# A change to a kernel

A Trainium2 kernel in raw Bass. Each change is traced through the code before it is run; then its result is given, and at the end why.

## The inputs

From the reference program:

~~~python
D_MODEL = 1024
BATCH = 1
SEQ = 512
DEPTH = 2
NSA_HEADS = 8
NSA_GROUPS = 2
NSA_HPG = NSA_HEADS // NSA_GROUPS
NSA_DK = 64
NSA_DV = 64
CMP_BLOCK = 32
CMP_STRIDE = 16
SLC_BLOCK = 64
N_SELECT = 16
WINDOW = 512
MLA_HEADS = 8
MLA_NOPE = 64
MLA_ROPE = 32
MLA_V = 64
MLA_Q_RANK = 384
MLA_KV_RANK = 256
ROPE_THETA = 10000.0
D_FF = 2816
N_MOD = 9
Q_BLOCK = 128
NORM_EPS = 1e-6
IN_SPLITS = (
    NSA_HEADS * NSA_DK,
    NSA_GROUPS * NSA_DK,
    NSA_GROUPS * NSA_DV,
    NSA_GROUPS * NSA_DK,
    NSA_GROUPS * NSA_DV,
    NSA_GROUPS * NSA_DK,
    NSA_GROUPS * NSA_DV,
    3 * NSA_HEADS,
    MLA_Q_RANK,
    MLA_KV_RANK,
    MLA_ROPE,
    2 * D_MODEL,
)
IN_TOTAL = sum(IN_SPLITS)
DEPTH_2 = 1
N_BRANCH = 4
BRANCH_WIDTH = 512
ML_HEADS = 4
ML_DK = 128
ML_DV = 128
FX_HEADS = 4
FX_DH = 128
LRU_WIDTH = 512
LRU_BLOCKS = 8
LRU_BLOCK = 64
CONV_WIDTH = 4
LRU_C = 8.0
GLA_HEADS = 4
GLA_DK = 64
GLA_DV = 128
GLA_RANK = 16
GLA_TAU = 16.0
D_FF_2 = 4 * D_MODEL
CHUNK = 64
def setup_inputs(seed=0):
    out = dict(first_inputs(seed))
    for name, value in second_inputs(seed + 1).items():
        if name != "x":
            out[name + "_2"] = value
    return out
def setup_inputs(seed=0):
    import zlib
    import numpy as np
    out = dict(_drawn_inputs(seed))
    spreads = {}
    factors = {'mla_q_norm': 8.0, 'mla_kv_norm': 3.878, 'fx_qnorm_g_2': 2.933, 'fx_knorm_g_2': 2.751}
    for name, (base, spread) in spreads.items():
        noise = np.random.default_rng([zlib.crc32(name.encode()), seed]).standard_normal(out[name].shape)
        drawn = base * np.exp(spread * noise) if base else spread * noise
        out[name] = __import__('jax').numpy.asarray(drawn.astype(out[name].dtype))
    for name, factor in factors.items():
        out[name] = (out[name] * factor).astype(out[name].dtype)
    return out
~~~

## The kernel

This version passes the check below. Parts that the changes do not touch are left out, as marked.

~~~python
S = 512
DM = 1024
FF1 = 22
FF2 = 32
NRAW = 5
NW = 3
AHEAD = 2
CHUNK_FF = 11
MIX_ADA = 10
def chunks(n, step):
    return [(a, min(step, n - a)) for a in range(0, n, step)]
def plan():
# ... lines 13 to 21 left out
    def ffn(g, u, d, nf, ahead=False):
        for a, n in chunks(nf, CHUNK_FF):
            for j in range(a, a + n):
                if ahead and j < 4:
                    continue
# ... lines 27 to 123 left out
def columns():
    at, n = {}, 0
    for name, w in ([(f"{x}{l}", w) for l in range(2) for x, w in
                       (("bada", 72), ("qn", 3), ("kvn", 2), ("pek", 32), ("pev", 32))]
                    + [("fin", 8), ("n1", 8), ("n2", 8), ("bml", 13), ("bfx", 8), ("blru", 8), ("bgla", 8), ("bg", 32),
# ... lines 129 to 137 left out
    def up(self, *keys, frees=None):
        self.n += 1
        for k in keys + ((("free", frees),) if frees else ()):
            if self.counted:
                assert self.at[k] >= self.n, k
            else:
                self.at[k] = self.n
        return self.sem, 1
# ... lines 146 to 148 left out
    def now(self):
        return self.sem, self.n
# ... lines 151 to 155 left out
    def wait_ge(self, sem, n):
        if self.seen.get(sem.name, 0) < n:
            self.seen[sem.name] = n
            if self.eng is not None:
                self.eng.wait_ge(sem, n)
# ... lines 161 to 202 left out
def program(nc, A, OUT):
# ... lines 204 to 207 left out
    MUL, ADD, SUB, MAX, MIN = ALU.mult, ALU.add, ALU.subtract, ALU.max, ALU.min
    todo = plan()
    cols, ncol = columns()
    slot, before, split = {}, {}, [i for i, t in enumerate(todo) if t[5]]
# ... lines 212 to 228 left out
    acc = sb(top, "acc", [128, 512])
    tmp = [sb(top, f"tmp{i}", [128, 512]) for i in range(4)]
# ... lines 231 to 239 left out
    with ExitStack() as c:
# ... lines 241 to 243 left out
        with ExitStack() as c1:
# ... lines 245 to 256 left out
            with ExitStack() as c2:
# ... lines 258 to 260 left out
                mT = [sb(c2, f"mT{i}", [128, 512]) for i in range(3)] + [acc]
# ... lines 262 to 347 left out
    def sem(name):
        return top.enter_context(nc.semaphore(name))
# ... lines 350 to 354 left out
    s_pe, s_act, s_dve, s_pool = (Signal(sem(n)) for n in ("pe_done", "act_done", "dve_done", "pool_done"))
# ... lines 356 to 382 left out
    def tensor_engine(pe, TE):
# ... lines 384 to 463 left out
        def square_sums(st, o):
            pe.wait_ge(*s_pool["sq", st])
            quarter_sums(o, 0, acc, True, False)
            pe.wait_ge(*s_act["tail", st, 1])
            ins = quarter_sums(o, 0, tmp[1], False, True)
            if st == "s":
                pe.wait_ge(*s_pool["sq fin"])
                quarter_sums(o, 1, more, True, False)
                pe.wait_ge(*s_act["tail fin", 1])
# ... lines 473 to 528 left out
        def ffn(st, last=None, first=False):
# ... lines 530 to 549 left out
            for a0, n in chunks(nf, CHUNK_FF):
                for jj in range(a0, a0 + n):
                    if first and jj < 4:
                        continue
# ... lines 554 to 576 left out
        def mix(l):
# ... lines 578 to 621 left out
            def latent_sums(k0):
                if k0 == 3:
                    o = take(("q2", st))
                    pe.wait_ge(*s_pool["cq", st, 2])
                    quarter_sums(o, 0, acc)
# ... lines 627 to 629 left out
                if k0 == 6:
                    by_token(("ms2", st), acc, 2, s_act["sums", st])
# ... lines 632 to 640 left out
            for h in range(8):
                fm(("uq", st, h), f"uq{l}", 3, h, qh, ql, ("cq", st))
                if h == 2:
                    row(("rk", st), acc)
# ... lines 645 to 740 left out
        def head_norm(br, sq, c):
            fill(c, 4)
            o = take(("hq", br))
            for h in range(4):
                pe.wait_ge(*s_pool["hsq", br, h])
                ins = quarter_sums(o, h, sq(h))
            ins.then_inc(*s_pe.up(("ps", ("hq", br))))
            fill(c, 1)
            by_token(("hs", br), sq(0), 4, s_act["sums", br])
# ... lines 750 to 940 left out
            s_pe.mark(("end", "s"))
            ring[:] = [list(range(8)), 0]
        pe.wait_ge(*IDENT)
        o = take(("ms", "f10", 0))
        for k in range(4):
            pe.wait_ge(*s_dve["sq0 pair", k])
            ins = sums(o, 4 * k, uf(2 * k + 1))
        ins.then_inc(*s_pe.up(("ps", ("ms", "f10", 0))))
        spare = take(("spare", "f10"))
        keep_warm(spare, 1)
        row(("r", "f10"), tmp[3], True)
        keep_warm(spare, 2)
        for l in range(2):
            ffn(f"f1{l}", ("d", "f20", FF1 - CHUNK_FF, 7), l == 0)
            mix(l)
            ffn(f"f2{l}", ("wo", f"m{l}", 7))
        second()
        ffn("up", ("wo", "s", 7))
    def scalar_engine(act, SC):
        tiles = Tiles(todo)
        rounded = [0]
        def get(name, k0, c0, ahead=AHEAD):
            i = tiles.get(name, k0, c0)
            while rounded[0] <= min(i + ahead, len(todo) - 1):
                t = rounded[0]
                rounded[0] += 1
                if todo[t][5]:
                    n = todo[t][2] * todo[t][4]
                    act.wait_ge(*landed(t))
                    if before[t] is not None:
                        act.wait_ge(*s_pe["w", before[t]])
                    SC.activation(wh[slot[t]][:, 0:n], raw[t % NRAW][:, 0:n], ACT.Copy).then_inc(*s_hi.up(("hi", t)))
            return i
        def side(st):
            if tiles.side:
                n, g, k = tiles.side.pop(0)
                if st == "f20" and 8 * g + k == MIX_ADA:
                    act.wait_ge(*table("crow f20"))
                    SC.activation(crow[:], crow[:], ACT.Silu).then_inc(*s_act.up(("crow", st)))
                get(n, 8 * g + k, 0)
        def fm(name, nk, c, k0=0, st=None):
            for a, n in chunks(nk, 8):
                get(name, k0 + a, c * 128)
                side(st)
        def tm(name, nk, per):
            for k0, n in chunks(nk, per):
                get(name, k0, 0)
        def copy(g, dst, src, key, scale=1.0):
            act.wait_ge(*s_pe["ps", g])
            SC.activation(dst, src, ACT.Copy, scale=scale).then_inc(*s_act.up(key, frees=g))
        def apply(st, n, dst, shift=None, before_k=None):
            for k in range(n):
                if before_k:
                    before_k(k)
                act.wait_ge(*s_dve["ap", st, k])
                if shift is None:
                    SC.activation(dst[:, k, :], tmp[k % 4][:], ACT.Copy).then_inc(*s_act.up(("uh", st, k)))
                else:
                    SC.activation(dst[:, k, :], tmp[k % 4][:], ACT.Identity, bias=shift(k), scale=1.0).then_inc(*s_act.up(("uh", st, k)))
        def square(st, m, dst):
            act.wait_ge(*s_pool["sq", st, 5])
            for i in range(2):
                act.wait_ge(*s_dve["x", st, m, i])
                w = slice(256 * i, 256 * i + 256)
# ... lines 1005 to 1010 stand in the diff
        def first_two(st, names, row_copy):
            (n0, c0), (n1, c1) = names
            get(n0, 0, c0 * 128)
            if st == "s":
                act.wait_ge(*s_dve["fin mean"])
                SC.activation(lE[1][:, sl(0)], lE[1][:, sl(0)], ACT.Sqrt).then_inc(*s_act.up(("root", st)))
                SC.activation(lE[1][:, sl(1)], lE[1][:, sl(1)], ACT.Sqrt).then_inc(*s_act.up(("root", "final")))
            else:
                act.wait_ge(*s_pe["ps", ("ms", st)])
                SC.activation(tmp[2][:, sl(0)], bank(("ms", st))[:, 0:128], ACT.Sqrt, bias=small[:, 94:95], scale=1.0 / DM).then_inc(
                    *s_act.up(("root", st), frees=("ms", st)))
            act.wait_ge(*s_pe["ps", ("r", st)])
            SC.activation(fours(row_copy), row_of(st), ACT.Copy).then_inc(*s_act.up(("row", st), *row_freed(st)))
            if st in MOD:
                act.wait_ge(*s_pe["ps", ("shift", st)])
                SC.activation(tmp[3][0:32, 256:512], bank(("shift", st))[0:32, 0:256], ACT.Copy).then_inc(*s_act.up(("shift copied", st)))
            get(n1, 0, c1 * 128)
        def normed(st):
            for k in range(8):
                act.wait_ge(*s_dve["ap", st, k])
                act.wait_ge(*s_pe["first two", st, k])
                if st in MOD:
                    SC.activation(uh[:, k, :], tmp[k % 4][:], ACT.Identity, bias=mod[:, MOD[st] + k:MOD[st] + k + 1], scale=1.0).then_inc(*s_act.up(("uh", st, k)))
                else:
                    SC.activation(uh[:, k, :], tmp[k % 4][:], ACT.Copy).then_inc(*s_act.up(("uh", st, k)))
        def spread(st, dg, wait=None, at=32):
            act.wait_ge(*(wait or s_dve["rstd", st]))
            SC.activation(dg[:, 256:512].rearrange("p (b n) -> p b n", n=128), small[:, at + 2:at + 4].unsqueeze(2).broadcast_to([128, 2, 128]),
                          ACT.Copy).then_inc(*s_act.up(("spread", ("r", st), 1)))
        def ffn(st, after, first=False):
            _, g, u, d, nf = stages[st]
            tiles.side = list(ADA.get(st, []))
            for a0, n in chunks(nf, CHUNK_FF):
                for j in range(n):
                    jj = a0 + j
                    s = tmp[jj % 4]
                    if jj == 1 and u and not first:
                        get(g, 0, 128)
                    elif jj > (0 if u else 1) and not (first and jj < 4):
                        fm(g, 8, jj, 0, st)
                    if not u:
                        act.wait_ge(*s_dve["relu", st, jj])
                        SC.activation(s[:], s[:], ACT.Square).then_inc(*s_act.up(("square", st, jj)))
                        if a0:
                            act.wait_ge(*s_pe["ps", ("d", st, a0 - CHUNK_FF, 7)])
                        act.wait_ge(*s_act["square", st, jj])
                        SC.activation(fh[:, j, :], s[:], ACT.Copy).then_inc(*s_act.up(("hh", st, jj)))
                        continue
                    if jj or first:
                        act.wait_ge(*s_pe["ps", ("g", st, jj)])
                        if jj > 3:
                            act.wait_ge(*s_dve["h", st, jj - 4])
                        SC.activation(s[:], bank(("g", st, jj))[:], ACT.Silu).then_inc(*s_act.up(("gate", st, jj), frees=("g", st, jj)))
                    else:
                        act.wait_ge(*s_dve["scaled", st])
                        SC.activation(s[:], s[:], ACT.Silu, bias=small[:, 80:81]).then_inc(*s_act.up(("gate", st, jj)))
                    if jj == 1 and not first:
                        get(u, 0, 128)
                    elif jj and not (first and jj < 4):
                        fm(u, 8, jj, 0, st)
                    act.wait_ge(*s_dve["prod", st, jj])
                    if a0:
                        act.wait_ge(*s_pe["ps", ("d", st, a0 - CHUNK_FF, 7)])
                    SC.activation(fh[:, j, :], s[:], ACT.Copy).then_inc(*s_act.up(("hh", st, jj)))
                for m in range(8):
                    fm(d, n, m, a0, st)
                    if m == 5 and a0 + n == nf and after:
                        root_ready()
                    if a0 + n == nf and st == "f21":
                        act.wait_ge(*s_dve["x", after, m])
                        if m == 0:
                            SC.activation(more[:], x[:, 0, :], ACT.Square, scale=col("fin")).then_inc(*s_act.up(("fin", 0)))
                        elif m < 7:
                            if m > 2:
                                act.wait_ge(*s_pool["fin", m - 2])
# ... lines 1086 to 1091 stand in the diff
                act.wait_ge(*s_pool["fin", 5])
                for i in range(2):
                    w = slice(256 * i, 256 * i + 256)
                    SC.activation(tmp[3][:, w], x[:, 7, w], ACT.Square, scale=col("fin", 7)).then_inc(*s_act.up(("tail fin", i)))
            while tiles.side:
                side(st)
            s_act.mark(("end", st))
            if after:
                raw_high(after, 7)
            act.wait_ge(*s_pe["end", st])
            act.wait_ge(*s_dve["end", st])
            act.wait_ge(*s_pool["end", st])
        def exps(st, n, u, P, F):
            p = P[n % 4]
            L = 128 * u + 128
            act.wait_ge(*s_dve["s", (st, n)])
            SC.activation(p[:, 0:L], p[:, 0:L], ACT.Exp, bias=few(F, n, 0), scale=-1.0, accum_out=few(F, n, 1)).then_inc(*s_act.up(("e", (st, n))))
        def turned(st, n, u, T):
            L = 128 * u + 128
            act.wait_ge(*s_pe["ps", ("T", (st, n))])
            if n > 2:
                act.wait_ge(*s_pe["pv", (st, n - 3)])
            SC.activation(T[n % 3][:, 0:L], bank(("T", (st, n)))[:, 0:L], ACT.Copy).then_inc(*s_act.up(("pt", (st, n)), frees=("T", (st, n))))
        def mix(l):
            st = f"m{l}"
            for i in range(4):
                if i > 1:
                    fm(f"inA{l}", 8, i)
                    copy(("q", st, i), oA[:, i, :], bank(("q", st, i))[:], ("q", st, i), -0.125)
                else:
                    act.wait_ge(*s_dve["scaled", st, i])
                    SC.activation(oA[:, i, :], oA[:, i, :], ACT.Identity, bias=small[:, 80 + i:81 + i], scale=-0.125).then_inc(*s_act.up(("q", st, i)))
            tiles.side = list(ADA.get(st, []))
            fm(f"inA{l}", 8, 4, 0, st)
            fm(f"inA{l}", 8, 5, 0, st)
            for i in range(2):
                fm(f"inA{l}", 8, 6 + i, 0, st)
                copy(("kk", st, i), kk[:, i, :], bank(("kk", st, i))[:], ("kk", st))
            for j16 in range(2):
                for n in "kv":
                    get(f"c1{n}{l}", 0, j16 * 1024)
            act.wait_ge(*s_pool["z1", st])
            for g in range(2):
                act.wait_ge(*s_pe["ps", ("c1", st, g)])
                for i in range(2):
                    SC.activation(hv[32 * i:32 * i + 31, 64 * g:64 * g + 64], bank(("c1", st, g))[32 * i:32 * i + 31, 0:64], ACT.Gelu_apprx_tanh).then_inc(
                        *s_act.up(("hv", st), frees=("c1", st, g)))
            def down(i):
                fm(f"inB{l}", 8, i, 0, st)
                copy(("dn", st, i), cq[:, i, :] if i < 3 else ckv[:, i - 3, :], bank(("dn", st, i))[:], ("dn", st, i))
            down(0)
            down(1)
            get(f"c2{l}", 0, 0)
            down(2)
            act.wait_ge(*s_dve["pc", st])
            SC.activation(v31(pc), v31(pc), ACT.Exp, scale=-1.0).then_inc(*s_act.up(("pc", st)))
            down(3)
            down(4)
            for k0 in (0, 3, 6):
                get(f"inT{l}", k0, 0)
                if k0 == 0:
                    copy(("q2", st), acc[:, 0:256], bank(("q2", st))[:, 0:256], ("sums", st))
            for b in range(4):
                act.wait_ge(*s_pe["ps", (("inT", st), b)])
# ... lines 1156 to 1161 left out
            for h in range(8):
                fm(f"uq{l}", 3, h)
                if h == 4:
                    apply(("ckv", st), 2, ch)
                for h2 in {4: (1,), 5: (2, 3), 6: (4, 5), 7: (6, 7)}.get(h, ()):
                    act.wait_ge(*s_dve["mk0", st])
                    SC.activation(mk[64:128, h2, :], mk[64:128, 0, :], ACT.Copy).then_inc(*s_act.up(("mkr", st)))
            for i in range(4):
                fm(f"uk{l}", 2, i)
                copy(("uk", st, i), mk[0:64, 2 * i, :], bank(("uk", st, i))[0:64, :], ("mk", st))
            tm(f"uv{l}", 2, 2)
            for b in range(4):
                copy((("uv", st), b), mv[:, b, :], bank((("uv", st), b))[:], ("mv", st))
            act.wait_ge(*s_pe["latent", st])
            def gate(n):
                m, x_ = n // 2, "AB"[n % 2]
                act.wait_ge(*s_pe["ps", ("g" + x_, st, m)])
                SC.activation((sA if n % 2 == 0 else sB)[:, m, :], bank(("g" + x_, st, m))[:], ACT.Tanh, scale=0.5).then_inc(
                    *s_act.up(("g" + x_, st, m), frees=("g" + x_, st, m)))
            def round_exps(r, half):
                for n, kind, h, i, br, g in tiles_of(r)[2 * half:2 * half + 2]:
                    p, L = mP[n % 8], 128 * i + 128
                    act.wait_ge(*s_dve["s", (st, n)])
                    SC.activation(p[:, 0:L], p[:, 0:L], ACT.Exp, bias=two(n, 0), scale=-1.0, accum_out=two(n, 1)).then_inc(*s_act.up(("e", (st, n))))
            def round_turned(r, half):
                for n, kind, h, i, br, g in tiles_of(r)[2 * half:2 * half + 2]:
                    L = 128 * i + 128
                    act.wait_ge(*s_pe["ps", ("T", (st, n))])
                    if n > 3:
                        act.wait_ge(*s_pe["pv", (st, n - 4)])
                    SC.activation(mT[n % 4][:, 0:L], bank(("T", (st, n)))[:, 0:L], ACT.Copy).then_inc(*s_act.up(("pt", (st, n)), frees=("T", (st, n))))
            for r in range(len(rounds) + 2):
                if r >= 2:
                    kind, h, parts = rounds[r - 2]
                    if parts[1] == ((3, 0) if kind == "mla" else (3, 1)):
                        copy(("o", st, kind, h), (oA if kind == "nsa" else oB)[:, h, :], bank(("o", st, kind, h))[:], ("o", st, kind, h))
                if r >= 1:
                    for n, quarter in sum(slots[r - 1], []):
                        if quarter == 3:
                            gate(n)
                for half in range(2):
                    if 1 <= r <= len(rounds):
                        round_turned(r - 1, half)
                    if r < len(rounds):
                        round_exps(r, half)
                for n, quarter in sum(slots[r], []):
                    if quarter == 0:
                        get(f"g{'AB'[n % 2]}{l}", 0, 128 * (n // 2))
            s_act.mark(("attend", st))
            act.wait_ge(*s_pe["attend", st])
            act.wait_ge(*s_dve["attend", st])
            for kind, o, h in (("mla", oB, oBh), ("nsa", oA, oAh)):
                for k in range(4):
                    act.wait_ge(*s_act["o", st, kind, k])
                    SC.activation(h[:, k, :], o[:, k, :], ACT.Copy).then_inc(*s_act.up(("oh", st, kind, k)))
            gate(15)
            for m in range(8):
                fm(f"wb{l}", 4, m)
                fm(f"wa{l}", 4, m)
                act.wait_ge(*s_dve["ysum", st, m])
                SC.activation(yh[:, m, :], sA[:, m, :], ACT.Copy, scale=0.5).then_inc(*s_act.up(("yh", st, m)))
            for m in range(8):
                fm(f"wo{l}", 8, m)
                if m == 5:
# ... lines 1226 to 1231 stand in the diff
            act.wait_ge(*s_pe["end", st])
            act.wait_ge(*s_dve["end", st])
            act.wait_ge(*s_pool["end", st])
        def feature(g, name, i, dst, bias, key, func=ACT.Identity, scale=1.0):
            fm(name, 8, i)
            act.wait_ge(*s_pe["ps", g])
            SC.activation(dst, bank(g)[:], func, bias=bias, scale=scale).then_inc(*s_act.up(key, frees=g))
        def log_sigmoid(t, src, wait, key):
            act.wait_ge(*wait)
            SC.activation(t, src, ACT.Abs).then_inc(*s_act.up((key, "abs")))
            act.wait_ge(*s_act.now())
            SC.activation(t, t, ACT.Exp, scale=-1.0).then_inc(*s_act.up((key, "exp")))
            act.wait_ge(*s_act.now())
            SC.activation(t, t, ACT.Ln, bias=1.0).then_inc(*s_act.up((key, "ln")))
        def settle(c):
            for m in c.settled():
                g = ("zg", c.n, m)
                act.wait_ge(*s_pe["ps", g])
                if c.n:
                    act.wait_ge(*s_dve["merged", c.n - 1, m])
                i = 8 * c.n + m
                SC.activation(sg[:, m, :], bank(g)[:], ACT.Tanh, bias=bgh[:, i:i + 1], scale=0.5).then_inc(*s_act.up(g, frees=g))
        def step(c, n):
            for _ in range(n):
                if c.m < 8:
                    m, k = c.step()
                    if k == 0:
                        get("zg", 0, 128 * (8 * c.n + m))
        def fill(c, n=1):
            for _ in range(n):
                settle(c)
                step(c, 1)
        def tokens(name):
            tm(name, 8, 2)
        def head_norm(br, hs, sq, c):
            settle(c)
            step(c, 4)
            settle(c)
            copy(("hq", br), sq(0), bank(("hq", br))[:], ("sums", br))
            step(c, 4)
            step(c, -c.k % 4)
            settle(c)
            for h in range(4):
                act.wait_ge(*s_dve["hn", br, h])
                SC.activation(bh[:, h, :], hs[:, h, :], ACT.Copy).then_inc(*s_act.up(("yh", br, h)))
                if h == 1:
                    step(c, 4)
        def merge(n, c):
            settle(c)
            while c.m < 8:
                step(c, 4)
                settle(c)
            for m in range(8):
                fm(f"br{n}", 4, m)
                if n == 3:
                    act.wait_ge(*s_dve["merged", 3, m])
                    SC.activation(muh[:, m, :], merged[:, m, :], ACT.Copy, scale=0.5).then_inc(*s_act.up(("muh", m)))
        def barrier(sec):
            s_act.mark(("end", sec))
            act.wait_ge(*s_pe["end", sec])
            act.wait_ge(*s_dve["end", sec])
            act.wait_ge(*s_pool["end", sec])
        def final(k):
            act.wait_ge(*s_dve["u", "s", 7])
            SC.activation(x[:, k, :], x[:, k, :], ACT.Identity, bias=0.0, scale=col("fin", k)).then_inc(*s_act.up(("fx", k)))
        def second():
# ... lines 1298 to 1308 left out
            copy(("r1",), acc[:], bank(("r1",))[:], "rowcopy")
# ... lines 1310 to 1400 left out
                feature(("lr", i), "zlru", i, rR[:, i % 2, :], col("blru", i), ("xb", i))
            for i in range(4):
                feature(("lr", 4 + i), "zlru", 4 + i, rgy[:, i, :], col("blru", 4 + i), ("rgy", i), ACT.Gelu_apprx_tanh)
            c = Clock(2)
            for i in range(4):
                act.wait_ge(*s_pe["ps", ("ga", i)])
                act.wait_ge(*s_dve["rhb"])
                act.wait_ge(*s_dve["rxc", 3])
                SC.activation(rR[:, i, :], bank(("ga", i))[:], ACT.Tanh, bias=rhb[:, i:i + 1], scale=0.5).then_inc(*s_act.up(("rR", i), frees=("ga", i)))
                act.wait_ge(*s_pe["ps", ("gx", i)])
                SC.activation(rI[:, i, :], bank(("gx", i))[:], ACT.Tanh, bias=rhb[:, 4 + i:5 + i], scale=0.5).then_inc(*s_act.up(("rI", i), frees=("gx", i)))
                fill(c)
                act.wait_ge(*s_dve["rlog", i])
                SC.activation(rT[:, i, :], rR[:, i, :], ACT.Tanh, scale=-1.0).then_inc(*s_act.up(("rT", i)))
                SC.activation(rR[:, i, :], rR[:, i, :], ACT.Exp).then_inc(*s_act.up(("ra", i)))
                fill(c)
            fill(c, 4)
            for i in range(4):
                act.wait_ge(*s_dve["rT", i])
                SC.activation(rT[:, i, :], rT[:, i, :], ACT.Sqrt, scale=0.25).then_inc(*s_act.up(("rs", i)))
            for i in range(4):
                act.wait_ge(*s_dve["ry", i])
                SC.activation(bh[:, i, :], rxc[:, i, :], ACT.Copy).then_inc(*s_act.up(("yh", 2, i)))
                fill(c, 3)
            barrier("lr")
            merge(2, c)
            get("gwa", 0, 0)
            for j in range(2):
                act.wait_ge(*s_pe["ps", ("la", j)])
                SC.activation(ggg[:, 1 + j, :], bank(("la", j))[:], ACT.Identity, bias=col("gba", j)).then_inc(*s_act.up(("la", j), frees=("la", j)))
                log_sigmoid(gE[:, j, :], ggg[:, 1 + j, :], s_act["la", j], ("gls", j))
            for i in range(4):
                feature(("gl", i), "zgla", i, gqk[:, i, :], col("bgla", i), ("gqk", i))
            for i in range(2):
                bc, kd = ghs[:, i, :], ghs[:, 2 + i, :]
                act.wait_ge(*s_dve["bc", i])
                SC.activation(gdec[:, i, :].unsqueeze(2), b64(bc)[:, :, 63:64], ACT.Exp).then_inc(*s_act.up(("gdec", i)))
                act.wait_ge(*s_dve["kd raw", i])
                SC.activation(kd, kd, ACT.Exp).then_inc(*s_act.up(("kd", i)))
                SC.activation(gE[:, i, :], bc, ACT.Exp).then_inc(*s_act.up(("gE", i)))
                act.wait_ge(*s_dve["gq", i])
                SC.activation(gE[:, i, :], bc, ACT.Exp, scale=-1.0).then_inc(*s_act.up(("gEn", i)))
            for i in range(4):
                feature(("gl", 4 + i), "zgla", 4 + i, tmp[i][:], col("bgla", 4 + i), ("gs", i))
                act.wait_ge(*s_act.now())
                SC.activation(ggg[:, i, :], tmp[i][:], ACT.Tanh, scale=0.5).then_inc(*s_act.up(("gg", i)))
            tokens("zglaT")
            c = Clock(3)
            for i in range(2):
                act.wait_ge(*s_dve["gk", i])
                copy(("kT", i), gE[:, i, :], bank(("kT", i))[:], ("kdT", i))
            fill(c, 7)
            for h in range(4):
                copy(("go", h), ghs[:, h, :], bank(("go", h))[:], ("ghs", h))
                if h == 1:
                    fill(c, 2)
            head_norm(3, ghs, squared_gla, c)
            barrier("gl")
            merge(3, c)
            act.wait_ge(*s_pe["before merge", 3])
            for m in range(8):
                fm("wo2", 8, m)
                if m == 5:
                    root_ready()
# ... lines 1465 to 1470 stand in the diff
        for k in range(0, 8, 2):
            act.wait_ge(*s_x_at(k))
            SC.activation(uf(k), x[:, k, :], ACT.Square).then_inc(*s_act.up(("sq0", k)))
        act.wait_ge(*table("crow f10"))
        SC.activation(crow[:], crow[:], ACT.Silu).then_inc(*s_act.up(("crow", "f10")))
        spread("f10", tmp[3], s_pool["rstd", "f10"])
        q0 = MOD["f10"]
        def rest(k):
            if k == 1:
                act.wait_ge(*s_dve["ap", "f10", 0])
                copy(("r", "f10"), more[:], bank(("r", "f10"))[:], ("row", "f10"))
            for g in (1, 0):
                get("ada0", 8 * g + k, 0, 0)
            get("gu10", k, 0, 0 if k < 7 else AHEAD)
            act.wait_ge(*s_dve["mod", 0, 1, k])
            act.wait_ge(*s_dve["mod", 0, 0, k])
        apply("f10", 8, uh, lambda k: mod[:, q0 + k:q0 + k + 1], rest)
        for l in range(2):
            if l:
                first_two("f11", (("g11", 0), ("u11", 0)), acc[:])
                normed("f11")
            ffn(f"f1{l}", f"m{l}", l == 0)
            first_two(f"m{l}", ((f"inA{l}", 0), (f"inA{l}", 1)), acc[:])
            normed(f"m{l}")
            mix(l)
            first_two(f"f2{l}", ((f"g2{l}", 0), (f"u2{l}", 0)), acc[:])
            normed(f"f2{l}")
            ffn(f"f2{l}", "f11" if l == 0 else "s")
        first_two("s", (("zml", 0), ("zml", 1)), lE[0][:])
        normed("s")
        second()
        first_two("up", (("up2", 0), ("up2", 1)), acc[:])
        ffn("up", None)
    def vector_engine(dve, V):
        tiles = Tiles(todo)
        rest = [0]
        def get(name, k0, c0, ahead=AHEAD):
            i = tiles.get(name, k0, c0)
            while rest[0] <= min(i + ahead, len(todo) - 1):
                t = rest[0]
                rest[0] += 1
                if todo[t][5]:
                    n, w = todo[t][2] * todo[t][4], slot[t]
                    dve.wait_ge(*s_hi["hi", t])
                    V.tensor_tensor(wl[w][:, 0:n], raw[t % NRAW][:, 0:n], wh[w][:, 0:n].bitcast(F32), SUB).then_inc(*s_lo.up(("lo", t)))
            return i
        def ada(st, l, g, k, ahead=AHEAD):
            i = get(f"ada{l}", 8 * g + k, 0, ahead)
            o = 72 * l + 8 * g + k
            v, op = (1.0, ADD) if g % 3 == 1 else (0.5, MUL) if g in (2, 8) else (0.0, ADD)
            dve.wait_ge(*landed(i))
            dve.wait_ge(*s_act["crow", "f20" if st == "f20" else "f10"])
            V.tensor_tensor_reduce(raw[i % NRAW][:], raw[i % NRAW][:], crow[:], 1.0, 0.0, MUL, ADD, mod[:, o:o + 1]).then_inc(*s_dve.up(("raw", i)))
            dve.wait_ge(*s_dve.now())
            dve.wait_ge(*CONST)
            V.tensor_scalar(mod[:, o:o + 1], mod[:, o:o + 1], col(f"bada{l}", 8 * g + k), v, ADD, op).then_inc(*s_dve.up(("mod", l, g, k)))
        def side(st):
            if tiles.side:
                n, g, k = tiles.side.pop(0)
                ada(st, int(n[3:]), g, k)
        def fm(name, nk, c, k0=0, st=None):
            for a, n in chunks(nk, 8):
                get(name, k0 + a, c * 128)
                side(st)
# ... lines 1535 to 1559 left out
        def first_two(st, names, row_copy):
            (n0, c0), (n1, c1) = names
            get(n0, 0, c0 * 128)
            if st == "s":
# ... lines 1564 to 1567 left out
                V.tensor_scalar(ra, rb, 1e-6, None, MUL).then_inc(*s_dve.up(("mean", "fin")))
                dve.wait_ge(*s_dve["mean", "fin"])
                V.scalar_tensor_tensor(ra, bank(("ms", "s"))[:, 128:256], 1.0 / DM, ra, MUL, ADD).then_inc(*s_dve.up("fin mean", frees=("ms", "s")))
# ... lines 1571 to 1594 left out
        def apply(st, key, src, n, g, dst_h, dst_l, scale, shift=None, before_k=None, after_k=None):
# ... lines 1596 to 1601 left out
            for k in range(n + 1):
# ... lines 1603 to 1613 left out
                elif after_k:
                    continue
# ... lines 1616 to 1626 left out
        def ffn(st, after, first=False):
            _, g, u, d, nf = stages[st]
            tiles.side = list(ADA.get(st, []))
            for a0, n in chunks(nf, CHUNK_FF):
                for j in range(n):
# ... lines 1632 to 1637 left out
                    if u and jj == 0 and not first:
                        for x_, t in (("g", tmp[0]), ("u", tmp[1])):
                            dve.wait_ge(*s_pe["ps", (x_, st, 0)])
                            dve.wait_ge(*s_act["row", st])
                            V.tensor_tensor(t[:], bank((x_, st, 0))[:], acc[:], MUL).then_inc(
# ... lines 1643 to 1654 left out
                    else:
                        dve.wait_ge(*s_pe["ps", ("g", st, jj)])
                        dve.wait_ge(*s_act["row", st])
                        V.scalar_tensor_tensor(s[:], bank(("g", st, jj))[:], 0.0, acc[:], MAX, MUL).then_inc(
                            *s_dve.up(("relu", st, jj), frees=("g", st, jj)))
                    low(fl[:, j, :], s[:], fh[:, j, :], s_act["hh", st, jj], ("h", st, jj))
                for m in range(8):
                    fm(d, n, m, a0, st)
                    gate = mod[:, MOD[st] + 16 + m:MOD[st] + 17 + m] if st in MOD else None
                    update(("d", st, a0, m), m, gate, ("x", after if a0 + n == nf else (st, a0), m))
                    if a0 + n == nf and after:
                        if m == 2 and after in MOD:
                            shift_columns(after)
                        if 0 < m < 7:
                            raw_low(after, m - 1)
# ... lines 1670 to 1672 left out
            if after:
                raw_low(after, 6)
                raw_low(after, 7)
# ... lines 1676 to 1683 left out
            V.tensor_tensor_reduce(P[n % 4][:, 0:L], bank(("S", (st, n)))[:, 0:L], bias, 1.0, 3.0e38, ADD, MIN, few(F, n, 0)).then_inc(
                *s_dve.up(("s", (st, n)), frees=("S", (st, n))))
# ... lines 1686 to 1698 left out
        def mix(l):
            st = f"m{l}"
            for i in range(2):
                dve.wait_ge(*s_pe["ps", ("q", st, i)])
                dve.wait_ge(*s_act["row", st])
                V.tensor_tensor(oA[:, i, :], bank(("q", st, i))[:], acc[:], MUL).then_inc(*s_dve.up(("scaled", st, i), frees=("q", st, i)))
# ... lines 1705 to 1777 left out
            spread(("rk", st), acc, 36)
# ... lines 1779 to 1815 left out
                        V.tensor_tensor_reduce(mP[n % 8][:, 0:L], bank(("S", (st, n)))[:, 0:L], bias, 1.0, 3.0e38, ADD, MIN, two(n, 0)).then_inc(
                            *s_dve.up(("s", (st, n)), *([("slope used", st, h)] if kind == "nsa" else []), frees=("S", (st, n))))
# ... lines 1818 to 1851 left out
            for m in range(8):
                fm(f"wo{l}", 8, m)
                update(("wo", st, m), m, mod[:, MOD[st] + 16 + m:MOD[st] + 17 + m], ("x", f"f2{l}", m))
                if m == 2:
                    shift_columns(f"f2{l}")
                if 0 < m < 7:
                    raw_low(f"f2{l}", m - 1)
            s_dve.mark(("end", st))
            raw_low(f"f2{l}", 6)
            raw_low(f"f2{l}", 7)
# ... lines 1862 to 2131 left out
                                           bank(("ds", i, n % 2))[:, sl(n // 2)], MUL, ADD).then_inc(
                        *s_dve.up(("gst", i), frees=("ds", i, n % 2)))
                fill(c)
            for h in range(4):
                g = ("gS", h)
                dve.wait_ge(*s_pe["ps", g])
                dve.wait_ge(*table("cmask"))
                V.tensor_tensor(tmp[h][:], bank(g)[:], gmask[:], MUL).then_inc(*s_dve.up(("gA", h), frees=g))
                if h % 2:
                    fill(c, 2)
            fill(c, 2)
            head_norm(3, ghs, lambda h: small[:, 72 + h:73 + h], ggg, c)
            barrier("gl")
            merge(3, c)
            for m in range(8):
                fm("wo2", 8, m)
                dve.wait_ge(*s_pool["fx", m])
                update(("wo", "s", m), m, None, ("x", "up", m))
                if m:
                    raw_low("up", m - 1)
            raw_low("up", 7)
            barrier("s")
        V.memset(small[:, 95:96], 0.0).then_inc(*s_dve.up("first"))
        V.memset(small[:, 94:95], 1e-6).then_inc(*s_dve.up("eps"))
        for k in range(1, 8, 2):
            dve.wait_ge(*s_x_at(k))
            V.tensor_tensor(uf(k), x[:, k, :], x[:, k, :], MUL).then_inc(*s_dve.up(("sq0", k)))
            dve.wait_ge(*s_dve.now())
            dve.wait_ge(*s_act["sq0", k - 1])
            V.tensor_tensor(uf(k), uf(k), uf(k - 1), ADD).then_inc(*s_dve.up(("sq0 pair", k // 2)))
        dve.wait_ge(*s_pe["ps", ("ms", "f10", 0)])
        V.reduce_sum(small[:, 0:4], bank(("ms", "f10", 0))[:, 0:16].rearrange("p (k b) -> p b k", b=4), AX.X).then_inc(
            *s_dve.up(("sum", "f10"), frees=("ms", "f10", 0)))
        dve.wait_ge(*s_dve.now())
        V.tensor_scalar(small[:, 0:4], small[:, 0:4], 1.0 / DM, 1e-6, MUL, ADD).then_inc(*s_dve.up(("mean", "f10")))
        ada("f10", 0, 1, 0, 0)
        dve.wait_ge(*s_pool["rstd", "f10"])
        spread(("r", "f10"), tmp[3], 32, range(1))
        def later(k):
            if k:
                ada("f10", 0, 1, k, 0)
            ada("f10", 0, 0, k, 0)
        def split(k):
            get("gu10", k, 0, 0 if k < 7 else AHEAD)
        q0 = MOD["f10"]
        apply("f10", ("u", "f10"), x, 8, ("r", "f10"), uh, ul, lambda k: mod[:, q0 + 8 + k:q0 + 9 + k], lambda k: mod[:, q0 + k:q0 + k + 1], later, split)
        for l in range(2):
            if l:
                first_two("f11", (("g11", 0), ("u11", 0)), acc[:])
            else:
                V.tensor_tensor(small[:, 64:72], col("fin", 0, 8), col("n1", 0, 8), MUL).then_inc(*s_dve.up("fn"))
            ffn(f"f1{l}", f"m{l}", l == 0)
            first_two(f"m{l}", ((f"inA{l}", 0), (f"inA{l}", 1)), acc[:])
            mix(l)
            first_two(f"f2{l}", ((f"g2{l}", 0), (f"u2{l}", 0)), acc[:])
            ffn(f"f2{l}", "f11" if l == 0 else "s")
        first_two("s", (("zml", 0), ("zml", 1)), lE[0][:])
        second()
        first_two("up", (("up2", 0), ("up2", 1)), acc[:])
        ffn("up", None)
    def pool_engine(pool, PO):
        def rstd(key, wait, at, n):
            pool.wait_ge(*wait)
            half = col("half", 0, 4)
            for j in range(n // 4):
# ... lines 2197 to 2213 stand in the diff
            pool.wait_ge(*s_pe["end", sec])
            pool.wait_ge(*s_act["end", sec])
            pool.wait_ge(*s_dve["end", sec])
        def mix(l):
            st = f"m{l}"
            pool.wait_ge(*s_dve["u", st, 7])
            PO.memset(kc[:], 0.0).then_inc(*s_pool.up(("z1", st)))
            PO.memset(vc[:], 0.0).then_inc(*s_pool.up(("z1", st)))
            PO.memset(hrep, 0.0).then_inc(*s_pool.up(("z1", st)))
            PO.memset(hv, 0.0).then_inc(*s_pool.up(("z1", st)))
            PO.memset(pc, 0.0).then_inc(*s_pool.up(("zp", st)))
            for i in range(3):
                pool.wait_ge(*s_act["dn", st, i])
                if i == 0:
                    PO.tensor_tensor(acc[:], cq[:, 0, :], cq[:, 0, :], MUL).then_inc(*s_pool.up(("cq", st, 0)))
                    continue
                t = tmp[i % 2]
                PO.tensor_tensor(t[:], cq[:, i, :], cq[:, i, :], MUL).then_inc(*s_pool.up(("cq1", st, i)))
                pool.wait_ge(*s_pool.now())
                PO.tensor_tensor(acc[:], acc[:], t[:], ADD).then_inc(*s_pool.up(("cq", st, i)))
            for i, t in ((3, acc2), (4, tmp[3][:])):
                pool.wait_ge(*s_act["dn", st, i])
                PO.tensor_tensor(t, ckv[:, i - 3, :], ckv[:, i - 3, :], MUL).then_inc(*s_pool.up(("ckv", st, i)))
            rstd(("cq", st), s_dve["mean q", st], 0, 4)
            rstd(("ckv", st), s_dve["mean2", st], 4, 4)
            p5v = p5.rearrange("p (i g h n) -> p i g h n", i=4, g=2, n=32)
            pool.wait_ge(*s_dve["pc", st, "scaled"])
            for g in range(2):
                for i in range(4):
                    PO.tensor_copy(p5v[:, i, g, :, :], pc.rearrange("p (i h g n) -> p i h g n", i=4, h=4, g=2)[:, i, :, g, :]).then_inc(*s_pool.up(("p5", st)))
            pool.wait_ge(*table(f"dist {st}"))
            pool.wait_ge(*s_pe["latent", st])
            pool.wait_ge(*s_dve["mk0", st])
            pool.wait_ge(*s_pool.now())
            for h in range(4):
                for g in range(2):
                    if h > 1:
                        pool.wait_ge(*s_dve["slope used", st, h - 2])
                    PO.tensor_scalar(slope[2 * (h % 2) + g][:], dist[:], -SLOPE[4 * g + h], None, MUL).then_inc(*s_pool.up(("slope", st, h, g)))
            squares(f"f2{l}")
            barrier(st)
        def head_norm(br, hs, sq, wait):
            for h in range(4):
                pool.wait_ge(*wait(h))
                PO.tensor_tensor(sq(h), hs[:, h, :], hs[:, h, :], MUL).then_inc(*s_pool.up(("hsq", br, h)))
            rstd(("h", br), s_dve["mean", "h", br], 0, 16)
        def second():
            pool.wait_ge(*s_act["rowcopy"])
            for k in range(8):
                pool.wait_ge(*s_act["fx", k])
                PO.tensor_tensor(x[:, k, :], x[:, k, :], acc[:], MUL).then_inc(*s_pool.up(("fx", k)))
            for h in range(4):
                for j in range(4):
                    pool.wait_ge(*s_act["lE", h, j])
                    PO.affine_select(out=lE[j][:, 0:128], in_=lE[j][:, 0:128], compare_op=ALU.is_ge, fill=0.0, base=0, pattern=[[1, 128]],
                                     channel_multiplier=-1).then_inc(*s_pool.up(("lE", h, j)))
            head_norm(0, lqk, squared_ml, lambda h: s_dve["hv", h])
            barrier("ml")
            for i in range(8):
                pool.wait_ge(*s_act["xqk", i])
                PO.tensor_tensor(xsq[:, i, :], xqk[:, i, :], xqk[:, i, :], MUL).then_inc(*s_pool.up(("xsq", i)))
            rstd("x", s_dve["mean", "x", 1], 0, 32)
            barrier("fx")
            barrier("lr")
# ... lines 2278 to 2283 left out
        for l in range(2):
# ... lines 2285 to 2288 left out
            barrier(f"f2{l}")
        second()
        s_pool.mark(("end", "up"))
    def sync_engine(sp, SY):
# ... lines 2293 to 2306 left out
        def after(*sections):
# ... lines 2308 to 2317 left out
        for l in range(2):
# ... lines 2319 to 2322 left out
            after(f"f1{l}")
# ... lines 2324 to 2330 left out
            if l == 0:
                upto("g20")
                after("m0")
                tab("crow f20", crow[:], A["crow"])
        for n, j, name, t in (("ml", 0, "zmlT", 1), ("fx", 1, "zfxT", 0), ("gl", 2, "zglaT", 0)):
# ... lines 2336 to 2344 left out
            if n == "gl":
                after("lr")
# ... lines 2347 to 2400 left out
def arrange(x):
# ... lines 2402 to 2482 left out
    put("fin", down(x["final_norm"]))
# ... lines 2484 to 2513 left out
~~~

## The check

Each version is built for the chip and then run in the instruction-level simulator with its race detector on. The run must end, and the outputs must be finite and agree with the reference within bounds. A version can fail by a data race, a semaphore race, a deadlock, NaN or inf, wrong values, a read of memory that it has not written, or a refusal by the build. The simulator fills memory that was never written with NaN and refuses most reads of bytes that still belong to an earlier tile. The race detector takes semaphore waits and drains, with what follows from them, as order. Queue order serves between TensorE's matmuls and transposes, except in the row-tile case below; on another engine it does not order a compute instruction's write after an earlier compute instruction's read, whatever the distance. It also counts as data races, when nothing orders them, two engines on one PSUM bank and 32-partition quadrant, reads included; two matmuls from different row tiles of one tiling mode into one bank and quadrant; and two Pool instructions in which different Q7 cores both read or both write the same 16 partitions, the cores being counted from each operand's start partition. A wait on an engine's compute instruction covers its earlier compute instructions. Most reads of SBUF or PSUM bytes last written under another tensor's name are refused, padding included.

## Change 1, to the kernel above

~~~diff
--- before.py
+++ after.py
@@ -1005,6 +1005,11 @@
                 SC.activation(dst[:, w], x[:, m, w], ACT.Square).then_inc(*s_act.up(("tail", st, i), ("tail", st)))
         def root_ready():
             SC.activation(small[:, 93:94], small[:, 94:95], ACT.Sqrt).then_inc(*s_act.up("root ready"))
+        def row_square(st, m):
+            act.wait_ge(*s_dve["x", st, m])
+            if m > 2:
+                act.wait_ge(*s_pool["sq", st, m - 2])
+            SC.activation(acc[:] if m == 0 else tmp[m % 2][:], x[:, m, :], ACT.Square).then_inc(*s_act.up(("x square", st, m)))
         def raw_high(st, m):
             act.wait_ge(*s_dve["x", st, m])
             SC.activation(uh[:, m, :], x[:, m, :], ACT.Copy, scale=scale(st, m)).then_inc(*s_act.up(("raw", st, m)))
@@ -1086,6 +1091,7 @@
                             SC.activation(tmp[2 + m % 2][:], x[:, m, :], ACT.Square, scale=col("fin", m)).then_inc(*s_act.up(("fin", m)))
                     if a0 + n == nf and after and m < 7:
                         raw_high(after, m)
+                        row_square(after, m)
             if after:
                 square(after, 7, tmp[1])
             if st == "f21":
@@ -1226,6 +1232,7 @@
                     root_ready()
                 if m < 7:
                     raw_high(f"f2{l}", m)
+                    row_square(f"f2{l}", m)
             square(f"f2{l}", 7, tmp[1])
             s_act.mark(("end", st))
             raw_high(f"f2{l}", 7)
@@ -1465,6 +1472,8 @@
                 if m == 7:
                     square("up", 7, tmp[1])
                 raw_high("up", m)
+                if m < 7:
+                    row_square("up", m)
             barrier("s")
         act.wait_ge(*s_dve["first"])
         SC.activation(small[:, 95:96], small[:, 95:96], ACT.Silu).then_inc(*s_act.up("first"))
@@ -2197,17 +2206,15 @@
                 a = at + 4 * j
                 PO.tensor_tensor(small[:, 32 + a:36 + a], small[:, a:a + 4], half, ALU.pow).then_inc(*s_pool.up(("rstd", key), ("rstd", key, j)))
         def squares(st, fin=False):
-            for m in range(7):
-                pool.wait_ge(*s_dve["x", st, m])
-                if m == 0:
-                    PO.tensor_tensor(acc[:], x[:, 0, :], x[:, 0, :], MUL).then_inc(*s_pool.up(("sq", st, 0)))
-                    continue
-                t = tmp[m % 2]
-                PO.tensor_tensor(t[:], x[:, m, :], x[:, m, :], MUL).then_inc(*s_pool.up(("sq1", st, m)))
-                pool.wait_ge(*s_pool.now())
-                PO.tensor_tensor(acc[:], acc[:], t[:], ADD).then_inc(*s_pool.up(("sq", st, m), ("sq", st)))
+            for m in range(1, 7):
+                pool.wait_ge(*s_act["x square", st, m])
+                if m > 1:
+                    pool.wait_ge(*s_pool["sq", st, m - 1])
+                PO.tensor_tensor(acc[:], acc[:], tmp[m % 2][:], ADD).then_inc(*s_pool.up(("sq", st, m), ("sq", st)))
                 if fin:
                     pool.wait_ge(*s_act["fin", m])
+                    if m > 1:
+                        pool.wait_ge(*s_pool["fin", m - 1])
                     PO.tensor_tensor(more[:], more[:], tmp[2 + m % 2][:], ADD).then_inc(*s_pool.up(("fin", m), "sq fin"))
         def barrier(sec):
             s_pool.mark(("end", sec))
~~~

### Trace

1. The diff, hunk by hunk.
- Hunk 1 defines `row_square(st, m)` on ScalarE. It squares `x[:, m, :]` into `acc` (m = 0) or `tmp[m % 2]`, and signals `("x square", st, m)`.
- Hunk 2 calls it in `ffn`'s last down loop for m = 0..6, with `st = after`.
- Hunk 3 calls it in `mix`'s `wo` loop for m = 0..6, with `st = f2{l}`.
- Hunk 4 calls it in the `wo2` loop for m = 0..6, with `st = "up"`.
- Hunk 5 makes Pool's `squares` add only, for m = 1..6. The keys `("sq", st, 0)` and `("sq1", st, m)` vanish, as do Pool's `s_dve["x", st, m]` and `s_pool.now()` waits. Waits on `sq m-1` and `fin m-1` come in. No PSUM bank, allocation or shape changes.

2. Pool's first trips, values and order.
- At m = 1 Pool waits `s_act["x square", st, 1]`. ScalarE issued square 0 (into `acc`) before square 1 (into `tmp[1]`), and a wait covers an engine's earlier instructions. Both operands are therefore written.
- At m = 2 Pool waits square 2 (`tmp[0]`) and `s_pool["sq", st, 1]`, so its read-modify-write of `acc` sees the completed earlier sum.
- At m = 6 it waits square 6 and sum 5.
- The sum holds x0² through x6², as before. The m = 7 term is still `square(..., 7, tmp[1])`, which PE adds through `quarter_sums(o, 0, tmp[1], False, True)`. Nothing is dropped or counted twice.

3. Is a scratch tile overwritten while Pool still reads it?
- The tiles are m = 1 `tmp[1]`, 2 `tmp[0]`, 3 `tmp[1]`, 4 `tmp[0]`, 5 `tmp[1]`, 6 `tmp[0]`.
- Square 3 waits `s_pool["sq", st, 1]`, the reader of square 1. Square 4 waits sum 2, square 5 sum 3, square 6 sum 4.
- The m = 7 write to `tmp[1]` starts with `act.wait_ge(*s_pool["sq", st, 5])`, the last reader of that tile. That also orders it behind square 5, on which sum 5 waited.
- `acc` is written by ScalarE only at m = 0, and Pool's sums follow it by semaphore.

4. Can the new ScalarE writes meet older accesses in `ffn`?
- `acc` is the row that VectorE multiplies by. Those products and the `low` reads of `s` precede VectorE's `update` in its program, and `act.wait_ge(*s_dve["x", st, m])` covers them.
- ScalarE itself read `tmp[jj % 4]` in `SC.activation(fh[:, j, :], s[:], ACT.Copy)`. Queue order does not serve for a later write.
- VectorE's `low(..., s_act["hh", st, jj], ...)` is tied to that copy, the down matmul and `x` update come after it, and ScalarE waits on that update. The chain returns to ScalarE by semaphores.
- The removed Pool version also wrote `tmp[m % 2]` only after `x m`, so towards other engines no write begins under a weaker condition.

5. The same question in `mix`.
- `mT[3]` is `acc`: ScalarE writes it and PE reads it. ScalarE passes `s_pe["attend", st]` before the output copies, so those reads are finished.
- Pool's early reads of `acc` and `tmp[i % 2]` for `cq` end at `("cq", st, 2)`, on which PE waits before `quarter_sums`. The chain runs on through PE, VectorE and `x`.
- ScalarE's `apply` reads of `tmp[k % 4]` feed `ch`, which PE consumes before `wo`. The latent matmuls are partly unprinted, but `act.wait_ge(*s_pe["latent", st])` stands in between.

6. The `wo2` loop.
- Pool reads `acc` in `PO.tensor_tensor(x[:, k, :], x[:, k, :], acc[:], MUL)` for k = 0..7. VectorE's own wait before `x up 0` names only `fx 0`.
- ScalarE's `barrier("ml")` waits `s_pool["end", "ml"]`, and Pool runs those eight multiplications before that mark. The reads are over long before.
- The `tmp` uses of GLA (`gA`, `gs`) end at `barrier("gl")`. VectorE's `merge(3)` precedes its own `x` updates.

7. `f21`, where `fin` is true: does a wait form a cycle?
- ScalarE at m = 1 issues `fin 1`, `raw_high`, then square 1. Pool then does sum 1 and fin 1.
- At m = 3 ScalarE needs `fin 1` and `sq 1`, both resting on m = 1 work already issued. At m = 6 it needs `fin 4` and `sq 4`.
- After the loop it needs `sq 5` and `fin 5`, which rest on squares and fins up to 5. No trip waits on a later one.
- `more` is a running sum too. The lost `s_pool.now()` used to cover its previous addition, and `s_pool["fin", m - 1]` now does so for m > 1. For m = 1, `s_act["fin", 1]` covers ScalarE's write of `more`.
- Square tiles are `tmp[0..1]` and fin tiles `tmp[2 + m % 2]`, which are disjoint.

8. Reads of `x` move to ScalarE. Could a later write of `x` overtake them?
- Sum 6 waits square 6, so Pool's end mark implies all seven reads. ScalarE waits on `s_pool["end", st]` before the next section, and hence before `final` rewrites `x`.
- In `ffn`, `s_act.mark(("end", st))` also comes after the squares. In `mix` and `second`, the end marks likewise follow the loops.

9. Names and legality.
- `after` takes m0, f20, f11, m1, f21, s, and "up" comes from `second`. The `x square` keys are unique and each has one producer.
- The last `ffn("up", None)` calls nothing, since `after` is tested first. m = 7 is excluded in all three loops.
- ScalarE Square over fp32 SBUF [128, 512] is already used by `square`. Pool's operands are SBUF fp32, within the Trainium skill's rule that GPSIMD has no PSUM access.
- Whether an unprinted line awaits `("sq", st, 0)` or `"sq1"` cannot be seen. The printed consumers use `sq 5` and `("sq", st)`, which survive.
- Square after `root_ready`'s Sqrt can at most cost a table load. The Trainium skill says the back end places a load before every activation that needs one.

10. Weighing. The riskiest new access is ScalarE overwriting `tmp[m % 2]` while Pool may still add from it. `act.wait_ge(*s_pool["sq", st, m - 2])` closes it, and the `sq 5` wait closes m = 7. The removed completion waits are replaced on both running sums. No cycle or stale operand appears in the printed lines, so the version is expected to pass. The remaining risk lies in unprinted users of the removed keys.

Verdict before the run: it passes the check (chance of passing: 90 in 100).

### Result

The version passed the check.

## Why change 1 passed

A near version failed with a data race:

~~~text
RaceCondition: Single-core race (core 0)
READ(s_more) without proper synchronization with prior op WRITE(s_more) which is Pool instruction #98, but this READ is only synchronized with Pool instructions through #97.
Prior Instruction I-28688 :  PL TensorTensor out=[dt.float32@s_more_set:[[512, 128], [1, 512]]] in=[dt.float32@s_more_set:[[512, 128], [1, 512]], dt.float32@s_tmp3_set:[[512, 128], [1, 512]]] op=AluOpType.add  update:S[pool_done]++1
Current Instruction I-28692 :  PL TensorTensor out=[dt.float32@s_more_set:[[512, 128], [1, 512]]] in=[dt.float32@s_more_set:[[512, 128], [1, 512]], dt.float32@s_tmp2_set:[[512, 128], [1, 512]]] op=AluOpType.add  update:S[pool_done]++1
~~~

From that version to this one:

~~~diff
--- before.py
+++ after.py
@@ -1010,5 +1010,5 @@
             if m > 2:
                 act.wait_ge(*s_pool["sq", st, m - 2])
-            SC.activation(acc[:] if m == 0 else tmp[m % 2][:], x[:, m, :], ACT.Square).then_inc(*s_act.up(("square", st, m)))
+            SC.activation(acc[:] if m == 0 else tmp[m % 2][:], x[:, m, :], ACT.Square).then_inc(*s_act.up(("x square", st, m)))
         def raw_high(st, m):
             act.wait_ge(*s_dve["x", st, m])
@@ -2208,5 +2208,5 @@
         def squares(st, fin=False):
             for m in range(1, 7):
-                pool.wait_ge(*s_act["square", st, m])
+                pool.wait_ge(*s_act["x square", st, m])
                 if m > 1:
                     pool.wait_ge(*s_pool["sq", st, m - 1])
@@ -2214,4 +2214,6 @@
                 if fin:
                     pool.wait_ge(*s_act["fin", m])
+                    if m > 1:
+                        pool.wait_ge(*s_pool["fin", m - 1])
                     PO.tensor_tensor(more[:], more[:], tmp[2 + m % 2][:], ADD).then_inc(*s_pool.up(("fin", m), "sq fin"))
         def barrier(sec):
~~~

The place most easily broken is Pool's second running sum, `more`, in `squares` with `fin` true. The old loop issued `s_pool.now()` after each multiplication from m = 1 on. That wait covered every earlier Pool instruction, including the previous addition into `more`. With the multiplication gone to ScalarE, that cover goes too.

The wait `s_pool["sq", st, m - 1]` does not replace it for `more`: trip m-1 issues its `acc` addition before its `more` addition, so the wait stops one instruction short. `s_act["fin", m]` reaches ScalarE's square and, for m > 2, the Pool addition `fin m - 2` on which that square waited, but not `fin m - 1`.

The line that holds is `pool.wait_ge(*s_pool["fin", m - 1])`, under `if m > 1`. The near version lacks it. Its message fits exactly: write #98 adds `s_tmp3` (odd m) into `s_more`, and the next addition, with `s_tmp2` (even m), is synchronized only through #97, the preceding `acc` sum. The trips are likely m = 1 and m = 2; m is not printed.

The rule here is that a Pool read of an earlier Pool write needs a wait that reaches that write, directly or through a later Pool compute instruction, or an explicit drain. The Trainium skill's stale-read warning concerns different Q7 cores; these operands start alike, so harm on a chip is not shown.

The other sum and the scratch tiles are closed by `sq m - 1`, `sq m - 2` and `sq 5`.

The trace in hindsight. Step 7 decided it: "the lost `s_pool.now()` used to cover its previous addition", with `s_pool["fin", m - 1]` in its place. Steps 2 and 3 closed `acc` and the scratch tiles; their trips recount correctly.

Step 9 is false in "`after` takes m0, f20, f11, m1, f21, s": `after` takes m0, f11, m1 and s, while f20 and f21 come from `mix` through `row_square(f"f2{l}", m)`. The keys stay unique. Step 9 is also false in saying that `square` already uses Square over [128, 512]: `square` works in halves of 256 columns, and the full-width form is printed in `SC.activation(more[:], x[:, 0, :], ACT.Square, scale=col("fin"))`, so the conclusion stands.

Step 4 leaned on the body of `low`, step 5 on partly unprinted latent sums, and step 6 on ScalarE's unprinted call of `barrier("ml")`. The pass settles, for the checker, the doubt about unseen users of the removed keys.

To carry over. When work moved to another engine takes a general completion wait with it, check each running sum left on the old engine for a wait that reaches its own previous addition; a wait on a neighbouring sum issued earlier in the trip falls short.
